# A change to a kernel

A Trainium2 kernel in Tile for eight cores. Each change is traced through the code before it is run; then its result is given, and at the end why.

## The inputs

From the reference program:

~~~python
D_MODEL = 1024
BATCH = 1
SEQ = 256
DEPTH = 2
N_MIXERS = 2
N_ATTN_LAYERS = (DEPTH + 1) // 2
N_RET_LAYERS = DEPTH // 2
NORM_EPS = 1e-6
N_NORMS = 6
D_FF = 2816
DILATED_GROUPS = ((128, 1), (512, 4), (2048, 16))
N_GROUPS = len(DILATED_GROUPS)
H_A = 16
DH_A = 64
D_A = H_A * DH_A
ATTN_IN_COLS = N_GROUPS * 3 * D_A
BLK = 64
NEG_INF = -1e30
NUM_BUCKETS = 32
REL_MAX_DISTANCE = 1024
H_R = 4
DK_R = D_MODEL // H_R
DV_R = 2 * D_MODEL // H_R
D_V = H_R * DV_R
RET_IN_COLS = 2 * H_R * DK_R + 3 * D_V
RET_CHUNK = 128
ROPE_BASE = 10000.0
kernel_name = "hybrid_dilated_attn_retention_macaron"
_drawn_inputs = setup_float32
def setup_float32(seed: int = 0) -> dict:
    key = jax.random.key(0)
    ks = jax.random.split(key, 12)
    f32 = jnp.float32
    x = jax.random.normal(ks[0], (BATCH, SEQ, D_MODEL), f32)
    norm_gains = 1.0 + 0.05 * jax.random.normal(ks[1], (DEPTH, N_NORMS, D_MODEL), f32)
    ffn_w_gate = jax.random.normal(ks[2], (DEPTH, 2, D_MODEL, D_FF), f32) * D_MODEL ** -0.5
    ffn_w_up = jax.random.normal(ks[3], (DEPTH, 2, D_MODEL, D_FF), f32) * D_MODEL ** -0.5
    ffn_w_down = jax.random.normal(ks[4], (DEPTH, 2, D_FF, D_MODEL), f32) * D_FF ** -0.5
    attn_w_in = jax.random.normal(ks[5], (N_ATTN_LAYERS, D_MODEL, ATTN_IN_COLS), f32) * D_MODEL ** -0.5
    attn_w_out = jax.random.normal(ks[6], (N_ATTN_LAYERS, D_A, D_MODEL), f32) * D_A ** -0.5
    rel_bias = 0.5 * jax.random.normal(ks[7], (N_GROUPS * H_A, NUM_BUCKETS), f32)
    ret_w_in = jax.random.normal(ks[8], (N_RET_LAYERS, D_MODEL, RET_IN_COLS), f32) * D_MODEL ** -0.5
    ret_w_out = jax.random.normal(ks[9], (N_RET_LAYERS, D_V, D_MODEL), f32) * D_V ** -0.5
    base = -(5.0 + jnp.arange(H_R, dtype=f32)) * math.log(2.0)
    ret_decay_logit = base[None, None, :] + 0.1 * jax.random.normal(ks[10], (N_RET_LAYERS, 2, H_R), f32)
    return {"x": x, "norm_gains": norm_gains, "ffn_w_gate": ffn_w_gate, "ffn_w_up": ffn_w_up,
            "ffn_w_down": ffn_w_down, "attn_w_in": attn_w_in, "attn_w_out": attn_w_out,
            "rel_bias": rel_bias, "ret_w_in": ret_w_in, "ret_w_out": ret_w_out,
            "ret_decay_logit": ret_decay_logit}
def setup_float32(seed=0):
    import zlib
    import numpy as np
    out = dict(_drawn_inputs(seed))
    spreads = {}
    factors = {}
    for name, (base, spread) in spreads.items():
        noise = np.random.default_rng([zlib.crc32(name.encode()), seed]).standard_normal(out[name].shape)
        drawn = base * np.exp(spread * noise) if base else spread * noise
        out[name] = __import__('jax').numpy.asarray(drawn.astype(out[name].dtype))
    for name, factor in factors.items():
        out[name] = (out[name] * factor).astype(out[name].dtype)
    return out
def setup_inputs():
    return {k: jnp.asarray(v).astype(jnp.bfloat16) for k, v in setup_float32(0).items()}
~~~

## The kernel

This version passes the check below.

~~~python
import math
import numpy as np
import concourse.bass as bass
import concourse.tile as tile
from concourse import mybir
G8 = [list(range(8))]
BF = mybir.dt.bfloat16
F32 = mybir.dt.float32
I32 = mybir.dt.int32
A = mybir.AluOpType
AF = mybir.ActivationFunctionType
AX = mybir.AxisListType
EPS = 1e-6
MAGIC = 1597463007.0
_C = (1.87625699, -1.25139632, 0.375139998)
CR = _C[2]
K0, K1 = _C[0] / CR, _C[1] / CR
D = 1024
FF = 352
CH = ((0, 128), (128, 128), (256, 96))
def input_shard_spec():
    c8 = ("core_a", "core_b", "hbm")
    return {
        "ffn_w_gate": (None, None, None, c8),
        "ffn_w_up": (None, None, None, c8),
        "ffn_w_down": (None, None, c8, None),
        "attn_w_out": (None, c8, None),
        "ret_w_out": (None, ("core_a", "core_b"), None),
        "ret_decay_logit": (None, None, ("core_a", "core_b")),
    }
def _bf16(a):
    import ml_dtypes
    return np.ascontiguousarray(np.asarray(a, dtype=np.float32).astype(ml_dtypes.bfloat16))
def _buckets(rel):
    half, max_exact = 16, 8
    n = np.abs(rel)
    large = max_exact + (np.log(np.maximum(n, 1) / max_exact) / np.log(1024 / max_exact) * (half - max_exact)).astype(
        np.int64
    )
    large = np.minimum(large, half - 1)
    return (rel > 0) * half + np.where(n < max_exact, n, large)
def _bias_table():
    variants = [(0, -1), (0, 0), (0, 1), (1, 0), (2, 0)]
    out = np.zeros((33, 5, 256), np.float32)
    dil = (1, 4, 16)
    for v, (g, sh) in enumerate(variants):
        for m in range(256):
            delta = 2 * (m - 127) + sh
            ok = delta % dil[g] == 0 and abs(delta) <= 64 * dil[g] and m < 255
            if ok:
                out[int(_buckets(np.array([delta]))[0]), v, m] = 1.0
            else:
                out[32, v, m] = -1e30
    return out
def _rope_tables():
    inv = 1.0 / (10000.0 ** np.linspace(0.0, 1.0, 128))
    inv = inv.astype(np.float32)
    out = np.zeros((2, 128, 2, 128), np.float32)
    for t in range(2):
        pos = (2 * np.arange(128) + t).astype(np.float32)
        ang = (inv[:, None] * pos[None, :]).astype(np.float32)
        out[t, :, 0] = np.cos(ang.astype(np.float64))
        out[t, :, 1] = np.sin(ang.astype(np.float64))
    return out
def _decay_tables():
    out = np.zeros((2, 128, 4, 2, 128), np.float32)
    j = np.arange(128)[:, None]
    i = np.arange(128)[None, :]
    for t in range(2):
        for s in range(2):
            diff = 2 * (i - j) + t - s
            out[t, :, 0, s] = np.maximum(diff, 0)
            out[t, :, 1, s] = (diff >= 0) / 16.0
            out[t, :, 2, s] = np.maximum(-diff, 0)
            out[t, :, 3, s] = (diff <= 0) / 16.0
    return out
def kernel(tc: tile.TileContext, ins: dict, outs: list) -> None:
    nc = tc.nc
    consts = dict(
        bias=nc.inline_tensor(_bf16(_bias_table().reshape(33, 1280)), name="bias_onehot"),
        rope=nc.inline_tensor(np.ascontiguousarray(_rope_tables().reshape(256, 256)), name="rope_tab"),
        decay=nc.inline_tensor(_bf16(_decay_tables().reshape(256, 1024)), name="decay_tab"),
        ident=nc.inline_tensor(
            _bf16(np.concatenate([np.eye(128), np.eye(128)[::-1]], axis=1)), name="ident_tab"
        ),
    )
    with (
        tc.sbuf_pool(name="wts", bufs=1) as wp,
        tc.sbuf_pool(name="wk", bufs=2) as wk,
        tc.psum_pool(name="ps", bufs=1) as ps,
        tc.tile_pool(name="dr", bufs=1, space=bass.MemoryType.DRAM) as dr,
        tc.manual_schedule(
            engines={
                mybir.EngineType.PE, mybir.EngineType.DVE, mybir.EngineType.Activation, mybir.EngineType.SP
            }
        ),
    ):
        _body(tc, ins, outs, consts, wp, wk, ps, dr)
def _body(tc, ins, outs, consts, wp, wk, ps, dr):
    nc = tc.nc
    PE, V, S, Gp, SY = nc.tensor, nc.vector, nc.scalar, nc.gpsimd, nc.sync
    pid = SY.partition_id()
    own_t = SY.snap(pid % 2)
    head = SY.snap(pid // 2)
    flight = []
    def ld(out, in_, depth=3):
        d = SY.dma_start(out=out, in_=in_)
        if len(flight) >= depth:
            tc.add_manual_dep(
                d.ins,
                flight[-depth],
                mybir.DependencyInfo(mybir.DependencyClass.Sync, mybir.DependencyReason.DATA),
                reason="loads in flight",
            )
        flight.append(d.ins.name)
    xin = wp.tile([128, 2, D], BF, name="xin")
    xsrc = ins["x"][0].rearrange("(i t) d -> i t d", t=2)
    ld(xin[:, 0], xsrc[:, 0], 9)
    idt = wp.tile([128, 256], BF, name="idt")
    ld(idt[:], consts["ident"][:, :], 9)
    ident, flip = idt[:, 0:128], idt[:, 128:256]
    dl = wp.tile([1, 2], BF, name="dl")
    ld(dl[:], ins["ret_decay_logit"][0].rearrange("a b -> b a"), 9)
    ld(xin[:, 1], xsrc[:, 1], 9)
    graw = wp.tile([128, 12, 8], BF, name="graw")
    gsrc = ins["norm_gains"].rearrange("l n (p k) -> p (l n) k", k=8)
    with nc.allow_non_contiguous_dma(reason="small gain table"):
        ld(graw[:, 0:1], gsrc[:, 0:1], 9)
    wg, wu, wd = {}, {}, {}
    queue = []
    def ldq(out, in_):
        queue.append((out, in_))
    def pump(n, after=None):
        for _ in range(min(n, len(queue))):
            out, in_ = queue.pop(0)
            d = SY.dma_start(out=out, in_=in_)
            if after is not None:
                tc.add_manual_dep(
                    d.ins,
                    after.ins.name,
                    mybir.DependencyInfo(mybir.DependencyClass.Sync, mybir.DependencyReason.DATA),
                    reason="loads follow an exchange",
                )
    def load_ffn(l, f, ld, extra=None):
        slot = l * 2 + f if l * f == 0 else 0
        g_ = wp.tile([128, 8, FF], BF, name=f"wg{l}{f}", tag=f"wg{slot}")
        u_ = wp.tile([128, 8, FF], BF, name=f"wu{l}{f}", tag=f"wu{slot}")
        d_ = wp.tile([128, 3, D], BF, name=f"wd{l}{f}", tag=f"wd{slot}")
        for dst, src in ((g_, ins["ffn_w_gate"]), (u_, ins["ffn_w_up"])):
            sv = src[l, f].rearrange("(p k) f -> p k f", k=8)
            for k in range(0, 8, 4):
                ld(dst[:, k : k + 4], sv[:, k : k + 4])
        if extra is not None:
            extra()
        ds_ = ins["ffn_w_down"][l, f]
        for c, (c0, n) in enumerate(CH):
            ld(d_[:n, c], ds_[c0 : c0 + n])
        wg[l, f], wu[l, f], wd[l, f] = g_, u_, d_
    xown = wp.tile([32, D], BF, name="xown")
    oh = wp.tile([33, 1280], BF, name="oh")
    rb = wp.tile([33, 3, 2], BF, name="rb")
    V.memset(rb[32:33], 1.0)
    def load_small():
        ld(xown[:], ins["x"][0, bass.ds(pid * 32, 32), :], 9)
        ld(oh[:], consts["bias"][:, :], 9)
        with nc.allow_non_contiguous_dma(reason="small tables"):
            for g in range(3):
                ld(rb[0:32, g], ins["rel_bias"][bass.ds(pid * 2 + 16 * g, 2), :].rearrange("r b -> b r"), 9)
            ld(graw[:, 1:12], gsrc[:, 1:12], 9)
    load_ffn(0, 0, lambda o, i: ld(o, i, 9), load_small)
    wqkv = wp.tile([128, 9, 8, 128], BF, name="wqkv")
    qsrc = ins["attn_w_in"][0].rearrange("(p k) (c f) -> p c k f", k=8, f=1024)
    for n, c in enumerate((1, 0, 4, 3, 7, 6, 2, 5, 8)):
        (ldq if n >= 5 else ld)(wqkv[:, c], qsrc[:, c, :, bass.ds(pid * 128, 128)])
    bias = wp.tile([128, 2, 6, 128], BF, name="bias")
    scr = dr.tile([10, 256], BF, name="scr")
    tbs = wp.tile([2, 5, 256], BF, name="tbs")
    wao = wp.tile([128, D], BF, name="wao")
    def queue_bias():
        for h in range(2):
            ldq(bias[:, h, 0:5], bass.AP(scr[:].tensor, scr[:].offset + h * 1280, [[1, 128], [256, 5], [1, 128]]))
    def queue_rest():
        ldq(wao[:], ins["attn_w_out"][0])
        load_ffn(0, 1, ldq)
        ldq(dtab[:], consts["decay"][bass.ds(own_t * 128, 128), :].rearrange("p (c s n) -> p c s n", c=4, s=2))
        load_ffn(1, 0, ldq)
        ldq(rtab[:], consts["rope"][:, :].rearrange("(t p) (c n) -> p t c n", t=2, c=2))
        ldq(rtq[:], consts["rope"][bass.ds(own_t * 128, 128), :].rearrange("p (c n) -> p c n", c=2))
        rsrc = ins["ret_w_in"][0].rearrange("(p k) f -> p k f", k=8)
        for t_, base, n in ((wrk, 1024, 256), (wrv, 2048, 512), (wrq, 0, 256), (wrf, 4096, 512), (wrb, 6144, 512)):
            step = 1024 // n
            for k in range(0, 8, step):
                ldq(t_[:, k : k + step], rsrc[:, k : k + step, bass.ds(head * n + base, n)])
        for c in range(4):
            ldq(wro[:, c], ins["ret_w_out"][0, c * 128 : c * 128 + 128])
        load_ffn(1, 1, ldq)
    rtab = wp.tile([128, 2, 2, 128], F32, name="rtab")
    rtq = wp.tile([128, 2, 128], F32, name="rtq")
    dtab = wp.tile([128, 4, 2, 128], BF, name="dtab")
    wrq = wp.tile([128, 8, 256], BF, name="wrq")
    wrk = wp.tile([128, 8, 256], BF, name="wrk")
    wrr = wp.tile([128, 3, 8, 512], BF, name="wrr")
    wrv, wrf, wrb = (wrr[:, i] for i in range(3))
    wro = wp.tile([128, 4, D], BF, name="wro")
    ones = wp.tile([128, 128], BF, name="ones")
    V.memset(ones[:], 1.0 / D)
    one = wp.tile([128, 128], BF, name="one")
    V.memset(one[:], 1.0)
    onesf = wp.tile([128, 128], F32, name="onesf")
    V.memset(onesf[:], 1.0)
    onef = onesf[0:1, 0:1]
    epsr = wp.tile([1, 128], F32, name="epsr")
    V.memset(epsr[:], EPS)
    onerow = onesf[0:1, 0:16]
    def warm(n):
        pw = ps.tile([128, 4, 128], F32, name="pw", tag="gu", bufs=3)
        for i in range(n):
            PE.matmul(
                pw[:], ones[:], ones[:].unsqueeze(1).to_broadcast([128, 4, 128]), start=(i == 0), stop=(i == n - 1)
            )
    def table(func, after):
        d = S.preload_act_table(func)
        if after is not None:
            tc.add_manual_dep(
                d.ins,
                after.ins.name,
                mybir.DependencyInfo(mybir.DependencyClass.NoSync, mybir.DependencyReason.DATA),
                reason="table order",
            )
    def newton(m, n, fill=()):
        fill = list(fill)
        def tmp(nm):
            return wk.tile([128, n], F32, name=nm, tag=f"{nm}_{n}")
        def gap():
            if fill:
                fill.pop(0)()
        y, a, z, p1, r = (tmp(x) for x in ("nw_y", "nw_a", "nw_z", "nw_p", "nw_r"))
        V.tensor_scalar(
            out=y[:].bitcast(I32), in0=m.bitcast(I32), scalar1=-0.5, scalar2=MAGIC, op0=A.mult, op1=A.add
        )
        V.tensor_tensor(out=a[:], in0=y[:], in1=y[:], op=A.mult)
        gap()
        V.tensor_tensor(out=z[:], in0=a[:], in1=m, op=A.mult)
        gap()
        V.scalar_tensor_tensor(out=p1[:], in0=z[:], scalar=K1, in1=z[:], op0=A.add, op1=A.mult)
        gap()
        V.scalar_tensor_tensor(out=r[:], in0=p1[:], scalar=K0, in1=y[:], op0=A.add, op1=A.mult)
        return r
    table(AF.Exp, None)
    warm(5)
    pdl = ps.tile([128, 2], F32, name="pdl", tag="st", bufs=2)
    PE.matmul(pdl[:], one[0:1, :], dl[:], start=True, stop=True)
    edl = wp.tile([128, 2], F32, name="edl")
    d = S.activation(out=edl[:], in_=pdl[:], func=AF.Exp)
    table(AF.Ln, d)
    lg = wp.tile([128, 2], F32, name="lg")
    d = S.activation(out=lg[:], in_=edl[:], func=AF.Ln, scale=-1.0, bias=1.0)
    gain = wp.tile([128, 12, 8], F32, name="gain")
    V.tensor_copy(gain[:, 0], graw[:, 0])
    def gb(l, n):
        return gain[:, l * 6 + n].unsqueeze(2)
    def gb2(l, n):
        return gain2[:, l * 6 + n].unsqueeze(2)
    def new_hm():
        return wk.tile([128, 2, 8, 128], BF, name="hm")
    def kj(hm, t, k):
        return hm[:, t].rearrange("p r (k j) -> p r k j", k=8)[:, :, k, :]
    def jk(hm, t, k):
        return hm[:, t].rearrange("p r (j k) -> p (r j) k", k=8)[:, :, k]
    hm0 = wk.tile([128, 8, 2, 128], BF, name="hm")
    for t in range(2):
        src = xin[:, t].rearrange("i (p k) -> i k p", k=8)
        for hf in range(2):
            tag, bufs = (("dn", 2), ("dn", 2), ("sm", 1), ("st", 2))[t * 2 + hf]
            pt = ps.tile([128, 4, 128], BF, name="pt", tag=tag, bufs=bufs)
            for k in range(4):
                PE.transpose(pt[:, k], src[:, hf * 4 + k], ident)
            if hf == 0:
                V.tensor_tensor(
                    out=hm0[:, 0:4, t], in0=pt[:], in1=gain[:, 0, 0:4].unsqueeze(2).to_broadcast([128, 4, 128]),
                    op=A.mult,
                )
            else:
                for k in range(4):
                    d = S.activation(
                        out=hm0[:, 4 + k, t], in_=pt[:, k], func=AF.Copy, scale=gain[:, 0, 4 + k : 5 + k]
                    )
        if t == 0:
            warm(2)
    ssq = wp.tile([128, 2], F32, name="ssq")
    xsq, xsq2 = (wrr[:, i, 0:2].rearrange("p a b -> p (a b)") for i in range(2))
    d = S.activation(out=xsq, in_=xin[:, 0], func=AF.Square, accum_out=ssq[:, 0:1])
    table(AF.Silu, d)
    V.scalar_tensor_tensor(
        out=xsq2, in0=xin[:, 1], scalar=1.0, in1=xin[:, 1], op0=A.mult, op1=A.mult, accum_out=ssq[:, 1:2]
    )
    ms0 = wp.tile([128, 2], F32, name="ms0")
    V.tensor_scalar(out=ms0[:], in0=ssq[:], scalar1=1.0 / D, scalar2=EPS, op0=A.mult, op1=A.add)
    r0 = newton(ms0[:], 2)
    r0d = wk.tile([128, 2, 128], F32, name="r0d", tag="f256", bufs=5)
    for t in range(2):
        V.tensor_scalar(out=r0d[:, t], in0=ident, scalar1=r0[:, t : t + 1], scalar2=None, op0=A.mult)
    for i, f in ((1, 0.5 * CR), (2, 1.0), (3, CR), (4, 1.0), (5, 0.5 * CR), (6, 1.0), (7, 0.5 * CR), (8, 1.0),
                 (9, CR), (10, 1.0), (11, 0.5 * CR)):
        Gp.tensor_scalar(out=gain[:, i], in0=graw[:, i], scalar1=f, scalar2=None, op0=A.mult)
    gain2 = wp.tile([128, 11, 8], F32, name="gain2")
    Gp.tensor_tensor(out=gain2[:], in0=gain[:, 0:11], in1=gain[:, 1:12], op=A.mult)
    def exchange(dst, src, stream, **how):
        with tc.collective(replica_groups=G8, shared_outs=[dst], sems=1, stream=stream) as cc:
            (sem,) = cc.sems
            inc = cc.remote_dma_broadcast_einops(dst, src, remote_sem=sem, **how)
            cc.wait_inc(sem, inc, acquire=[dst])
    def a2a(part, t):
        recv = wk.tile([128, 8, 128], BF, name=f"recv{t}", bufs=1)
        exchange(recv[:], part[:].rearrange("p s k j -> p s (k j)"), f"s{t}", rearrange="R p S f -> S p R f")
        return recv
    def ag(dst, src, stream):
        exchange(dst, src, stream, repeat="R p f -> S p R f")
    def evict_bank(pds, part, q, fn):
        o = part[:, :, q * 4 : q * 4 + 4, :].rearrange("p s k j -> p k s j")
        return fn(o, pds[q][:].rearrange("p k (s j) -> p k s j", s=8))
    def evict_part(pds, part):
        ev = []
        for q in range(2):
            o = part[:, :, q * 4 : q * 4 + 4, :].rearrange("p s k j -> p k s j")
            i = pds[q][:].rearrange("p k (s j) -> p k s j", s=8)
            ev.append(V.tensor_copy(o, i) if q == 0 else S.activation(out=o, in_=i, func=AF.Copy))
        return ev
    def new_pds():
        return [ps.tile([128, 4, 128], F32, name=f"pd{q}", tag="dn", bufs=2) for q in range(2)]
    xT = [None, None]
    def own_rows():
        pto = ps.tile([128, 8, 32], BF, name="pto", tag="st", bufs=2)
        osrc = xown[:].rearrange("r (p k) -> r k p", k=8)
        for k in range(8):
            PE.transpose(pto[:, k], osrc[:, k], ident[0:32, 0:32])
        for t in range(2):
            x_ = wk.tile([128, 8, 16], F32, name=f"xT{t}")
            V.tensor_copy(x_[:], pto[:].rearrange("p k (j t) -> p t k j", t=2)[:, t])
            xT[t] = x_
    B3 = [128, 8, 16]
    def mean_sq(src, t, eps):
        st = ps.tile([128, 16], F32, name="st", tag="st", bufs=2)
        PE.matmul(st[:], epsr[:], eps, start=True, stop=False)
        sq = wk.tile(B3, BF, name=f"sq{t}")
        S.activation(out=sq[:], in_=src, func=AF.Square)
        def mm():
            for k in range(8):
                PE.matmul(st[:], ones[:], sq[:, k], start=False, stop=(k == 7))
            return st
        return mm
    def residual_gain(t, pre):
        xg = wk.tile(B3, F32, name=f"xg{t}", bufs=1)
        Gp.tensor_tensor(out=xg[:], in0=xT[t][:], in1=gb(*pre).to_broadcast(B3), op=A.mult)
        return xg
    def chain(t, recv, slots, post, pre, m_prev, nxt, mixer=False, loads=0):
        hm, s, ms = nxt
        if pre is not None:
            xg = residual_gain(t, pre)
        sm = ps.tile(B3, F32, name="sm", tag="sm", bufs=1)
        for n, r in enumerate(slots):
            PE.matmul(
                sm[:], ident, recv[:, r].rearrange("p (k j) -> p k j", k=8),
                start=(n == 0), stop=(n == len(slots) - 1),
            )
        mm = mean_sq(sm[:], t, onerow if m_prev is None else m_prev[0:1, :])
        if pre is not None:
            hgg = wk.tile(B3, F32, name=f"hgg{t}", bufs=1)
            V.tensor_tensor(out=hgg[:], in0=sm[:], in1=gb2(*post).to_broadcast(B3), op=A.mult)
        hg = wk.tile(B3, F32, name=f"hg{t}", bufs=1)
        V.tensor_tensor(out=hg[:], in0=sm[:], in1=gb(*post).to_broadcast(B3), op=A.mult)
        fill = list((yield) or ())
        def gap():
            if fill:
                fill.pop(0)()
        st = mm()
        rs = newton(st[:], 16, fill[:3])
        fill = fill[3:]
        gap()
        rb_ = rs[:].unsqueeze(1).to_broadcast(B3)
        hr = wk.tile(B3, F32, name=f"hr{t}", bufs=1)
        x_ = wk.tile(B3, F32 if pre is not None else BF, name=f"xT{t}" if pre is not None else f"xo{t}")
        if pre is not None:
            hr2 = wk.tile(B3, F32, name=f"hr2{t}", bufs=1)
            V.tensor_tensor(out=hr2[:], in0=hgg[:], in1=rb_, op=A.mult)
            Gp.tensor_tensor(out=hr[:], in0=hg[:], in1=rb_, op=A.mult)
            gap()
            snd = wk.tile([128, 128], BF, name=f"snd{t}")
            so = snd[:].rearrange("p (j k) -> p k j", k=8) if mixer else snd[:].rearrange("p (k j) -> p k j", k=8)
            d = V.tensor_tensor(out=so, in0=hr2[:], in1=xg[:], op=A.add)
            ag(hm[:, t], snd[:], f"s{t}")
            pump(loads, d)
        while fill:
            gap()
        yield
        if pre is not None:
            Gp.tensor_tensor(out=x_[:], in0=hr[:], in1=xT[t][:], op=A.add)
        else:
            V.tensor_tensor(out=hr[:], in0=hg[:], in1=rb_, op=A.mult)
            V.tensor_tensor(out=x_[:], in0=hr[:], in1=xT[t][:], op=A.add)
        xT[t] = x_
        if pre is not None:
            mm2 = mean_sq(x_[:], t, onerow)
        yield
        if pre is not None:
            st2 = mm2()
        fill = yield
        if pre is not None:
            r2 = newton(st2[:], 16, fill or ())
            ag(s[:, t], r2[:], f"q{t}")
            S.copy(ms[t][:], st2[0:1, :])
        yield
    def run(gen):
        for _ in gen:
            pass
    def out_rows(t):
        row = wk.tile([16, 128, 8], BF, name="row")
        for hf in range(2):
            pr = ps.tile([16, 4, 128], BF, name="pr", tag="gu", bufs=3)
            for k in range(4):
                PE.transpose(pr[:, k], xT[t][:, hf * 4 + k], ident)
            o = row[:, :, hf * 4 : hf * 4 + 4].rearrange("r p k -> r k p")
            if hf == 0:
                V.tensor_copy(o, pr[:])
            else:
                S.activation(out=o, in_=pr[:], func=AF.Copy)
        big = (wqkv, wrr)[t][0:16].rearrange("p a b c -> p (a b c)")[:, 0 : 8 * D]
        every = big.rearrange("p (r d) -> p r d", r=8)
        ag(every, row[:].rearrange("r p k -> r (p k)"), f"s{t}")
        SY.dma_start(out=outs[0][0].rearrange("(r j t) d -> t j r d", r=8, t=2)[t], in_=every)
    def new_stage():
        return (
            new_hm(),
            wk.tile([128, 2, 8, 16], F32, name="sall"),
            [wk.tile([1, 16], F32, name=f"ms{t}") for t in range(2)],
        )
    def gate_up(l, f, t, stage):
        hm, s, _ = stage
        h = wk.tile([128, 3, 128], BF, name=f"h{t}")
        sb = s[:, t].rearrange("p r j -> p (r j)")
        pgs, sls = {}, {}
        def mm(c, which):
            c0, n = CH[c]
            if which == 0:
                pgs[c] = ps.tile([128, 2, 128], F32, name="pg", tag="gu", bufs=3)
            w_ = (wg, wu)[which][l, f]
            for k in range(8):
                PE.matmul(pgs[c][:n, which], w_[:, k, c0 : c0 + n], kj(hm, t, k), start=(k == 0), stop=(k == 7))
        def gs(c):
            n = CH[c][1]
            gs_ = wk.tile([128, 128], F32, name="gs", tag="gs", bufs=3)
            V.tensor_tensor(out=gs_[:n], in0=pgs[c][:n, 0], in1=sb[:n], op=A.mult)
            sls[c] = wk.tile([128, 128], BF, name="sl", tag="sl", bufs=3)
            S.activation(out=sls[c][:n], in_=gs_[:n], func=AF.Silu, scale=CR)
        def hh(c):
            n = CH[c][1]
            V.tensor_tensor(out=h[:n, c], in0=pgs[c][:n, 1], in1=sls[c][:n], op=A.mult)
        return mm, gs, hh, h
    def down_mm(pds, l, f, h, c):
        c0, n = CH[c]
        wv = wd[l, f][:n, c].rearrange("q (p k) -> q k p", k=8)
        for kk in range(8):
            PE.matmul(
                pds[kk // 4][:, kk % 4], wv[:, kk], h[:n, c],
                start=(c == 0 and kk % 4 == 0), stop=(c == 2 and kk % 4 == 3),
            )
    def down_out(pds, t, loads):
        part = wk.tile([128, 8, 8, 16], BF, name=f"part{t}", bufs=1)
        ev = evict_part(pds, part)
        recv = a2a(part, t)
        pump(loads, ev[-1])
        return recv
    def down(l, f, t, h, loads=0):
        pds = new_pds()
        for c in range(3):
            down_mm(pds, l, f, h, c)
        return down_out(pds, t, loads)
    def half(l, f, t, stage, other, loads):
        mm, gs, hh, h = gate_up(l, f, t, stage)
        order = [(c, w_) for c in range(3) for w_ in range(2)]
        for u in order[:3]:
            mm(*u)
        next(other)
        mm(*order[3])
        def last():
            mm(*order[4])
            mm(*order[5])
            gs(2)
        other.send([lambda: gs(0), lambda: gs(1), lambda: hh(0), last, lambda: hh(1), lambda: hh(2)])
        pds = new_pds()
        down_mm(pds, l, f, h, 0)
        next(other)
        down_mm(pds, l, f, h, 1)
        next(other)
        down_mm(pds, l, f, h, 2)
        part = wk.tile([128, 8, 8, 16], BF, name=f"part{t}", bufs=1)
        evict_bank(pds, part, 0, S.copy)
        ev = evict_bank(pds, part, 1, S.copy)
        recv = a2a(part, t)
        pump(loads, ev)
        next(other)
        return recv
    def ffn(l, f, stage, p1, post, pre, mixer=False, loads=0, out_rows=None):
        nxt = new_stage() if pre is not None else (None, None, None)
        rc0 = half(l, f, 0, stage, p1, loads)
        n0 = chain(0, rc0, range(8), post, pre, stage[2][0], nxt, mixer, loads)
        rc1 = half(l, f, 1, stage, n0, loads)
        if out_rows is not None:
            out_rows(0)
        n1 = chain(1, rc1, range(8), post, pre, stage[2][1], nxt, mixer, loads)
        return nxt, n1
    stage0 = new_stage()
    stage = new_stage()
    s0 = stage0[1][:].rearrange("p t r j -> p (t r j)")
    pgs = [ps.tile([128, 2, 256], F32, name="pg0", tag="gu", bufs=3) for _ in CH]
    for k in range(8):
        for c, (c0, n) in enumerate(CH):
            PE.matmul(
                pgs[c][:n, 0], wg[0, 0][:, k, c0 : c0 + n], hm0[:, k].rearrange("p t n -> p (t n)"),
                start=(k == 0), stop=(k == 7),
            )
    prs = ps.tile([128, 256], F32, name="prs", tag="st", bufs=2)
    hh = wk.tile([128, 3, 2, 128], BF, name="hh", bufs=1)
    pus = []
    for c, (c0, n) in enumerate(CH):
        pu = ps.tile([128, 256], F32, name="pu", tag=("dn", "dn", "sm")[c], bufs=(2, 2, 1)[c])
        for k in range(8):
            PE.matmul(
                pu[:n], wu[0, 0][:, k, c0 : c0 + n], hm0[:, k].rearrange("p t n -> p (t n)"),
                start=(k == 0), stop=(k == 7),
            )
        pus.append(pu)
        if c == 0:
            PE.matmul(prs[:], onesf[:], r0d[:].rearrange("p t n -> p (t n)"), start=True, stop=True)
            V.tensor_copy(s0, prs[:])
    sl0 = []
    for c, (c0, n) in enumerate(CH):
        gs = wk.tile([128, 256], F32, name="gs0", tag="f256", bufs=5)
        V.tensor_tensor(out=gs[:n], in0=pgs[c][:n, 0], in1=s0[:n], op=A.mult)
        sl = wk.tile([128, 256], BF, name="sl0", bufs=3)
        dsl = S.activation(out=sl[:n], in_=gs[:n], func=AF.Silu, scale=CR)
        sl0.append(sl)
    for c, (c0, n) in enumerate(CH):
        V.tensor_tensor(out=hh[:n, c].rearrange("p t n -> p (t n)"), in0=pus[c][:n], in1=sl0[c][:n], op=A.mult)
    own_rows()
    for g, v0, nv in ((0, 0, 2), (0, 2, 1), (1, 3, 1), (2, 4, 1)):
        pb = ps.tile([2, 512], F32, name="pb", tag="gu", bufs=3)
        PE.matmul(pb[:, : nv * 256], rb[:, g], oh[:, v0 * 256 : (v0 + nv) * 256], start=True, stop=True)
        S.activation(
            out=tbs[:, v0 : v0 + nv], in_=pb[:, : nv * 256].rearrange("p (v m) -> p v m", v=nv), func=AF.Copy
        )
    table(AF.Exp, dsl)
    mms = [mean_sq(xT[t][:], t, onerow) for t in range(2)]
    SY.dma_start(out=scr[:].rearrange("(h v) m -> h v m", h=2), in_=tbs[:])
    queue_bias()
    queue_rest()
    rc0 = down(0, 0, 0, hh[:, :, 0], 1)
    for t in range(2):
        st2 = mms[t]()
        S.copy(stage0[2][t][:], st2[0:1, :])
    n0 = chain(0, rc0, range(8), (0, 1), (0, 2), stage0[2][0], stage, True, 1)
    rc1 = down(0, 0, 1, hh[:, :, 1], 1)
    p1 = chain(1, rc1, range(8), (0, 1), (0, 2), stage0[2][1], stage, True, 1)
    next(n0)
    run(n0)
    hm, s, ms = stage
    qT = wp.tile([128, 3, 2, 128], BF, name="qT")
    kT = wp.tile([128, 3, 2, 128], BF, name="kT")
    vv = wp.tile([128, 2, 384], BF, name="vv")
    def s_column(row):
        pc = ps.tile([128, 1], F32, name="pc", tag="st", bufs=2)
        PE.matmul(pc[:], row, onef, start=True, stop=True)
        sc_ = wk.tile([128, 1], F32, name="scol", bufs=4)
        V.tensor_scalar(out=sc_[:], in0=pc[:], scalar1=CR, scalar2=None, op0=A.mult)
        return sc_
    def qk(t, g, tag, bufs):
        st_ = s[:, t].rearrange("p r j -> p (r j)")
        pq = ps.tile([128, 2, 128], F32, name="pq", tag=tag, bufs=bufs)
        for w_ in (1, 0):
            for k in range(8):
                PE.matmul(pq[:, w_], wqkv[:, g * 3 + w_, k], jk(hm, t, k), start=(k == 0), stop=(k == 7))
        def ev(w_):
            V.scalar_tensor_tensor(
                out=(kT if w_ else qT)[:, g, t], in0=pq[:, w_], scalar=CR if w_ else 0.125 * CR, in1=st_,
                op0=A.mult, op1=A.mult,
            )
        return [lambda: ev(1), lambda: ev(0)]
    def values(t):
        pv = ps.tile([128, 3, 128], F32, name="pv", tag="dn", bufs=2)
        for g in range(3):
            for k in range(8):
                PE.matmul(
                    pv[:, g], jk(hm, t, k), wqkv[:, g * 3 + 2, k], start=(g == 0 and k == 0), stop=(g == 2 and k == 7)
                )
        scol = s_column(s[0:1, t].rearrange("p r j -> p (r j)"))
        return S.activation(out=vv[:, t], in_=pv[:].rearrange("p g f -> p (g f)"), func=AF.Copy, scale=scol[:])
    diags, pTs, pds_ = {}, {}, {}
    def bias_of(t, h, c):
        return bias[:, h, (1, 2, 3, 4)[c] if t == 0 else (0, 1, 3, 4)[c]]
    KT = ((0, 0), (0, 1), (1, None), (2, None))
    def scores(t, h):
        hs_ = slice(h * 64, h * 64 + 64)
        sc = ps.tile([128, 4, 128], F32, name="sc", tag="gu", bufs=3)
        if t == 0:
            PE.matmul(sc[:], flip, bias[:, h, 1:5], start=True, stop=False)
        else:
            bv = bias[:, h].rearrange("p (a b) n -> p a (b n)", a=2)[:, :, 0:256]
            PE.matmul(sc[:].rearrange("p (a b) n -> p a (b n)", a=2), flip, bv, start=True, stop=False)
        PE.matmul(sc[:, 0:2], qT[hs_, 0, t], kT[hs_, 0], start=False, stop=False)
        PE.matmul(sc[:, 2], qT[hs_, 1, t], kT[hs_, 1, t], start=False, stop=False)
        PE.matmul(sc[:, 3], qT[hs_, 2, t], kT[hs_, 2, t], start=False, stop=True)
        nm = wk.tile([128, 1], F32, name="nm", bufs=4)
        V.reduce_max(out=nm[:], in_=sc[:].rearrange("p a b -> p (a b)"), axis=AX.X)
        dg = wk.tile([128, 128], BF, name="dg", bufs=4)
        V.tensor_scalar(out=dg[:], in0=ident, scalar1=nm[:], scalar2=-1.0, op0=A.mult, op1=A.mult)
        diags[t, h] = dg
    def scores_t(t, h):
        hs_ = slice(h * 64, h * 64 + 64)
        sc = ps.tile([128, 4, 128], F32, name="sct", tag="gu", bufs=3)
        for c, (g, kt) in enumerate(KT):
            PE.matmul(sc[:, c], bias_of(t, h, c), flip, start=(c == 0), stop=False)
            PE.matmul(sc[:, c], kT[hs_, g, t if kt is None else kt], qT[hs_, g, t], start=False, stop=False)
        pds_[t, h] = sc
    def probs(t, h):
        sc = pds_[t, h]
        PE.matmul(sc[:], one[:], diags[t, h][:].unsqueeze(1).to_broadcast([128, 4, 128]), start=False, stop=True)
        pT = wk.tile([128, 4, 128], BF, name="pT", tag="b512", bufs=8)
        d = S.activation(
            out=pT[:].rearrange("p a b -> p (a b)"), in_=sc[:].rearrange("p a b -> p (a b)"), func=AF.Exp
        )
        pTs[t, h] = pT
        return d
    pos = {}
    def weighted(t, h):
        if h == 0:
            pos[t] = ps.tile([128, 2, 128], F32, name="po", tag="dn", bufs=2)
        hs_ = slice(h * 64, h * 64 + 64)
        for c in range(4):
            PE.matmul(pos[t][hs_, 1], one[:, 0:64], pTs[t, h][:, c], start=(c == 0), stop=False)
        for c, (g, kt) in enumerate(KT):
            PE.matmul(
                pos[t][hs_, 0], vv[:, t if kt is None else kt, g * 128 + h * 64 : g * 128 + h * 64 + 64],
                pTs[t, h][:, c], start=False, stop=(c == 3),
            )
        if h == 1:
            rec = wk.tile([128, 128], F32, name="rec")
            V.reciprocal(out=rec[:], in_=pos[t][:, 1])
            V.tensor_tensor(out=oT[:, t], in0=pos[t][:, 0], in1=rec[:], op=A.mult)
    def out_proj(t):
        part = wk.tile([128, 8, 8, 16], BF, name=f"part{t}", bufs=1)
        pds = [ps.tile([128, 4, 128], F32, name=f"pda{q}", tag="gu", bufs=3) for q in range(2)]
        wv = wao[:].rearrange("q (p k) -> q k p", k=8)
        for kk in range(8):
            PE.matmul(pds[kk // 4][:, kk % 4], wv[:, kk], oT[:, t], start=True, stop=True)
        ev = evict_part(pds, part)
        r = a2a(part, t)
        pump(2, ev[-1])
        return r, ev[-1]
    oT = wp.tile([128, 2, 128], BF, name="oT")
    nxt = new_stage()
    next(p1)
    e0 = qk(0, 0, "gu", 3)
    next(p1)
    e1 = qk(0, 1, "gu", 3)
    for e in e0:
        e()
    next(p1)
    e2 = qk(0, 2, "gu", 3)
    for e in e1:
        e()
    next(p1)
    next(p1)
    for e in e2:
        e()
    vev = values(0)
    pump(10, vev)
    def now(ev):
        for e in ev:
            e()
    now(qk(1, 0, "dn", 2))
    scores(0, 0)
    now(qk(1, 1, "dn", 2))
    scores(0, 1)
    scores_t(0, 0)
    now(qk(1, 2, "dn", 2))
    probs(0, 0)
    scores_t(0, 1)
    values(1)
    probs(0, 1)
    scores(1, 0)
    weighted(0, 0)
    scores(1, 1)
    scores_t(1, 0)
    weighted(0, 1)
    probs(1, 0)
    scores_t(1, 1)
    rc0, _ = out_proj(0)
    n0 = chain(0, rc0, range(8), (0, 3), (0, 4), None, nxt, loads=2)
    probs(1, 1)
    weighted(1, 0)
    weighted(1, 1)
    rc1, dev = out_proj(1)
    p1 = chain(1, rc1, range(8), (0, 3), (0, 4), None, nxt, loads=2)
    next(n0)
    next(n0)
    dmask = wp.tile([128, 2, 2, 128], F32, name="dmask")
    for dd in range(2):
        ex = wk.tile([128, 2, 128], F32, name="ex", tag="f256", bufs=5)
        dex = S.activation(out=ex[:], in_=dtab[:, 2 * dd], func=AF.Exp, scale=lg[:, dd : dd + 1])
        V.tensor_tensor(out=dmask[:, dd], in0=ex[:], in1=dtab[:, 2 * dd + 1], op=A.mult)
    table(AF.Silu, dex)
    run(n0)
    stage = nxt
    stage, p1 = ffn(0, 1, stage, p1, (0, 5), (1, 0), loads=3)
    stage, p1 = ffn(1, 0, stage, p1, (1, 1), (1, 2), True, loads=3)
    hm, s, ms = stage
    rkT = wp.tile([128, 2, 2, 128], BF, name="rkT")
    rqT = wp.tile([128, 2, 128], BF, name="rqT")
    rv = wp.tile([128, 2, 512], BF, name="rv")
    T2 = [128, 2, 128]
    def rope(pk, tab, scale, out):
        ts_ = wk.tile(T2, F32, name="rt", tag="f256", bufs=5)
        V.tensor_tensor(out=ts_[:], in0=tab, in1=scale.unsqueeze(1).to_broadcast(T2), op=A.mult)
        a_ = wk.tile(T2, F32, name="ra", tag="f256", bufs=5)
        V.tensor_tensor(out=a_[:], in0=pk[:], in1=ts_[:, 0].unsqueeze(1).to_broadcast(T2), op=A.mult)
        b_ = wk.tile(T2, F32, name="rb_", tag="f256", bufs=5)
        V.tensor_tensor(out=b_[:], in0=pk[:], in1=ts_[:, 1].unsqueeze(1).to_broadcast(T2), op=A.mult)
        V.tensor_tensor(out=out[0], in0=a_[:, 0], in1=b_[:, 1], op=A.subtract)
        V.tensor_tensor(out=out[1], in0=b_[:, 0], in1=a_[:, 1], op=A.add)
    def key(t, c, pk):
        for k in range(8):
            PE.matmul(pk[:, c], wrk[:, k, c * 128 : c * 128 + 128], jk(hm, t, k), start=(k == 0), stop=(k == 7))
    def value(t):
        pv = ps.tile([128, 512], F32, name="prv", tag="dn", bufs=2)
        for k in range(8):
            PE.matmul(pv[:], jk(hm, t, k), wrv[:, k], start=(k == 0), stop=(k == 7))
        return pv
    def value_out(t, pv):
        scol = s_column(s[0:1, t].rearrange("p r j -> p (r j)"))
        S.activation(out=rv[:, t], in_=pv[:], func=AF.Copy, scale=scol[:])
    pidv = V.partition_id()
    ot = V.snap(pidv % 2)
    next(p1)
    pk = ps.tile(T2, F32, name="pk", tag="gu", bufs=3)
    key(0, 0, pk)
    next(p1)
    key(0, 1, pk)
    next(p1)
    pv = value(0)
    run(p1)
    rope(pk, rtab[:, 0], s[:, 0].rearrange("p r j -> p (r j)"), [rkT[:, c, 0] for c in range(2)])
    value_out(0, pv)
    hmo = wp.tile([128, 8, 128], BF, name="hmo")
    V.tensor_copy(hmo[:].unsqueeze(1), hm[:, bass.ds(ot, 1)])
    def hmo_k(k):
        return hmo[:].rearrange("p r (j k) -> p (r j) k", k=8)[:, :, k]
    pk = ps.tile(T2, F32, name="pk", tag="gu", bufs=3)
    key(1, 0, pk)
    key(1, 1, pk)
    pq = ps.tile(T2, F32, name="prq", tag="gu", bufs=3)
    for c in range(2):
        for k in range(8):
            PE.matmul(pq[:, c], wrq[:, k, c * 128 : c * 128 + 128], hmo_k(k), start=(k == 0), stop=(k == 7))
    so = wp.tile([128, 8, 16], F32, name="so")
    V.tensor_copy(so[:].unsqueeze(1), s[:, bass.ds(ot, 1)])
    rope(pk, rtab[:, 1], s[:, 1].rearrange("p r j -> p (r j)"), [rkT[:, c, 1] for c in range(2)])
    rope(pq, rtq[:], so[:].rearrange("p r j -> p (r j)"), [rqT[:, c] for c in range(2)])
    pv = value(1)
    value_out(1, pv)
    scol = s_column(so[0:1].rearrange("p r j -> p (r j)"))
    sg = [wk.tile([128, 512], BF, name=f"sg{dd}", tag="b512", bufs=8) for dd in range(2)]
    def gate(dd, w_):
        for hf in range(2):
            pg = ps.tile([128, 256], F32, name="prg", tag="gu", bufs=3)
            for k in range(8):
                PE.matmul(pg[:], hmo_k(k), w_[:, k, hf * 256 : hf * 256 + 256], start=(k == 0), stop=(k == 7))
            S.activation(out=sg[dd][:, hf * 256 : hf * 256 + 256], in_=pg[:], func=AF.Silu, scale=scol[:])
    gate(0, wrf)
    pS = ps.tile(T2, F32, name="pS", tag="gu", bufs=3)
    for s_i in range(2):
        for c in range(2):
            PE.matmul(pS[:, s_i], rkT[:, c, s_i], rqT[:, c], start=(c == 0), stop=(c == 1))
    ams = []
    for dd in range(2):
        am = wk.tile(T2, BF, name="am")
        V.tensor_tensor(out=am[:], in0=pS[:], in1=dmask[:, dd], op=A.mult)
        ams.append(am)
    pys = []
    mv = wp.tile([128, 2, 2], F32, name="mv")
    for dd in range(2):
        py = ps.tile([128, 512], F32, name="py", tag="dn", bufs=2)
        for s_i in range(2):
            PE.matmul(py[:], ams[dd][:, s_i], rv[:, s_i], start=(s_i == 0), stop=(s_i == 1))
        bs = wk.tile([128, 6], F32, name="bs")
        V.bn_stats(out=bs[:], in_=py[:])
        V.bn_aggr(out=mv[:, dd], in_=bs[:])
        pys.append(py)
    gate(1, wrb)
    mvar = wp.tile([128, 2], F32, name="mvar")
    V.tensor_scalar(out=mvar[:], in0=mv[:, :, 1], scalar1=EPS, scalar2=None, op0=A.add)
    rr = newton(mvar[:], 2)
    rs2 = wp.tile([128, 2], F32, name="rs2")
    V.tensor_scalar(out=rs2[:], in0=rr[:], scalar1=CR, scalar2=None, op0=A.mult)
    yn = []
    for dd in range(2):
        y_ = wk.tile([128, 512], BF, name="yn", tag="b512", bufs=8)
        V.tensor_scalar(
            out=y_[:], in0=pys[dd][:], scalar1=mv[:, dd, 0:1], scalar2=rs2[:, dd : dd + 1],
            op0=A.subtract, op1=A.mult,
        )
        yn.append(y_)
    zz = [wk.tile([128, 512], BF, name=f"zz{dd}", tag="b512", bufs=8) for dd in range(2)]
    for dd in range(2):
        for hf in range(2):
            sl_ = slice(hf * 256, hf * 256 + 256)
            V.tensor_tensor(out=zz[dd][:, sl_], in0=yn[dd][:, sl_], in1=sg[dd][:, sl_], op=A.mult)
    yT = wp.tile([128, 4, 128], BF, name="yT")
    for hf in range(2):
        pT = ps.tile([128, 2, 128], F32, name="pyT", tag="dn", bufs=2)
        for c in range(2):
            cc_ = slice((hf * 2 + c) * 128, (hf * 2 + c) * 128 + 128)
            for dd in range(2):
                PE.matmul(pT[:, c], zz[dd][:, cc_], ident, start=(dd == 0), stop=(dd == 1))
        if hf == 0:
            V.tensor_copy(yT[:, 0:2], pT[:])
        else:
            S.activation(out=yT[:, 2:4], in_=pT[:], func=AF.Copy)
    part = wk.tile([128, 8, 8, 16], BF, name="part0", bufs=1)
    pds = new_pds()
    for kk in range(8):
        for c in range(4):
            wv = wro[:, c].rearrange("q (p k) -> q k p", k=8)
            PE.matmul(pds[kk // 4][:, kk % 4], wv[:, kk], yT[:, c], start=(c == 0), stop=(c == 3))
    ev = evict_part(pds, part)
    recv = a2a(part, 0)
    pump(99, ev[-1])
    nxt = new_stage()
    n0 = chain(0, recv, [2 * hh for hh in range(4)], (1, 3), (1, 4), None, nxt)
    p1 = chain(1, recv, [2 * hh + 1 for hh in range(4)], (1, 3), (1, 4), None, nxt)
    run(n0)
    _, p1 = ffn(1, 1, nxt, p1, (1, 5), None, out_rows=out_rows)
    run(p1)
    out_rows(1)
~~~

## The check

Each version is built for the chip and then run in the instruction-level simulator with its race detector on. The run must end, and the outputs must be finite and agree with the reference within bounds. A version can fail by a data race, a semaphore race, a deadlock, NaN or inf, wrong values, a read of memory that it has not written, or a refusal by the build. The simulator fills memory that was never written with NaN and refuses most reads of bytes that still belong to an earlier tile. Tile gives a tile its slot at its first write; tiles of one tag take their slots in the order in which the code first writes them, while other ready work may be reordered; a deadlock over slots is found when the kernel is built. The race detector takes semaphore waits and drains, with what follows from them, as order. Queue order serves between TensorE's matmuls and transposes, except in the row-tile case below; on another engine it does not order a compute instruction's write after an earlier compute instruction's read, whatever the distance. It also counts as data races, when nothing orders them, two engines on one PSUM bank and 32-partition quadrant, reads included; two matmuls from different row tiles of one tiling mode into one bank and quadrant; and two Pool instructions in which different Q7 cores both read or both write the same 16 partitions, the cores being counted from each operand's start partition. A wait on an engine's compute instruction covers its earlier compute instructions. Most reads of SBUF or PSUM bytes last written under another tensor's name are refused, padding included.

## Change 1, to the kernel above

~~~diff
--- before.py
+++ after.py
@@ -353,7 +353,7 @@
         xg = wk.tile(B3, F32, name=f"xg{t}", bufs=1)
         Gp.tensor_tensor(out=xg[:], in0=xT[t][:], in1=gb(*pre).to_broadcast(B3), op=A.mult)
         return xg
-    def chain(t, recv, slots, post, pre, m_prev, nxt, mixer=False, loads=0):
+    def chain(t, recv, slots, post, pre, m_prev, nxt, mixer=False, loads=(0, 0)):
         hm, s, ms = nxt
         if pre is not None:
             xg = residual_gain(t, pre)
@@ -369,11 +369,14 @@
             V.tensor_tensor(out=hgg[:], in0=sm[:], in1=gb2(*post).to_broadcast(B3), op=A.mult)
         hg = wk.tile(B3, F32, name=f"hg{t}", bufs=1)
         V.tensor_tensor(out=hg[:], in0=sm[:], in1=gb(*post).to_broadcast(B3), op=A.mult)
-        fill = list((yield) or ())
+        pe_work, fill = (yield) or (None, ())
+        fill = list(fill)
         def gap():
             if fill:
                 fill.pop(0)()
         st = mm()
+        if pe_work is not None:
+            pe_work()
         rs = newton(st[:], 16, fill[:3])
         fill = fill[3:]
         gap()
@@ -389,7 +392,7 @@
             so = snd[:].rearrange("p (j k) -> p k j", k=8) if mixer else snd[:].rearrange("p (k j) -> p k j", k=8)
             d = V.tensor_tensor(out=so, in0=hr2[:], in1=xg[:], op=A.add)
             ag(hm[:, t], snd[:], f"s{t}")
-            pump(loads, d)
+            pump(loads[0], d)
         while fill:
             gap()
         yield
@@ -439,12 +442,12 @@
         h = wk.tile([128, 3, 128], BF, name=f"h{t}")
         sb = s[:, t].rearrange("p r j -> p (r j)")
         pgs, sls = {}, {}
-        def mm(c, which):
+        def mm(c, which, ks=range(8)):
             c0, n = CH[c]
-            if which == 0:
+            if which == 0 and ks[0] == 0:
                 pgs[c] = ps.tile([128, 2, 128], F32, name="pg", tag="gu", bufs=3)
             w_ = (wg, wu)[which][l, f]
-            for k in range(8):
+            for k in ks:
                 PE.matmul(pgs[c][:n, which], w_[:, k, c0 : c0 + n], kj(hm, t, k), start=(k == 0), stop=(k == 7))
         def gs(c):
             n = CH[c][1]
@@ -481,12 +484,13 @@
         for u in order[:3]:
             mm(*u)
         next(other)
-        mm(*order[3])
+        mm(*order[3], range(4))
         def last():
+            mm(*order[3], range(4, 8))
             mm(*order[4])
             mm(*order[5])
-            gs(2)
-        other.send([lambda: gs(0), lambda: gs(1), lambda: hh(0), last, lambda: hh(1), lambda: hh(2)])
+        other.send((last, [lambda: gs(0), lambda: gs(1), lambda: hh(0), lambda: gs(2), lambda: hh(1)]))
+        hh(2)
         pds = new_pds()
         down_mm(pds, l, f, h, 0)
         next(other)
@@ -497,10 +501,10 @@
         evict_bank(pds, part, 0, S.copy)
         ev = evict_bank(pds, part, 1, S.copy)
         recv = a2a(part, t)
-        pump(loads, ev)
+        pump(loads[1], ev)
         next(other)
         return recv
-    def ffn(l, f, stage, p1, post, pre, mixer=False, loads=0, out_rows=None):
+    def ffn(l, f, stage, p1, post, pre, mixer=False, loads=(0, 0), out_rows=None):
         nxt = new_stage() if pre is not None else (None, None, None)
         rc0 = half(l, f, 0, stage, p1, loads)
         n0 = chain(0, rc0, range(8), post, pre, stage[2][0], nxt, mixer, loads)
@@ -558,9 +562,9 @@
     for t in range(2):
         st2 = mms[t]()
         S.copy(stage0[2][t][:], st2[0:1, :])
-    n0 = chain(0, rc0, range(8), (0, 1), (0, 2), stage0[2][0], stage, True, 1)
+    n0 = chain(0, rc0, range(8), (0, 1), (0, 2), stage0[2][0], stage, True, (1, 1))
     rc1 = down(0, 0, 1, hh[:, :, 1], 1)
-    p1 = chain(1, rc1, range(8), (0, 1), (0, 2), stage0[2][1], stage, True, 1)
+    p1 = chain(1, rc1, range(8), (0, 1), (0, 2), stage0[2][1], stage, True, (1, 1))
     next(n0)
     run(n0)
     hm, s, ms = stage
@@ -673,7 +677,7 @@
     for e in e2:
         e()
     vev = values(0)
-    pump(10, vev)
+    pump(14, vev)
     def now(ev):
         for e in ev:
             e()
@@ -695,12 +699,12 @@
     probs(1, 0)
     scores_t(1, 1)
     rc0, _ = out_proj(0)
-    n0 = chain(0, rc0, range(8), (0, 3), (0, 4), None, nxt, loads=2)
+    n0 = chain(0, rc0, range(8), (0, 3), (0, 4), None, nxt, loads=(1, 3))
     probs(1, 1)
     weighted(1, 0)
     weighted(1, 1)
     rc1, dev = out_proj(1)
-    p1 = chain(1, rc1, range(8), (0, 3), (0, 4), None, nxt, loads=2)
+    p1 = chain(1, rc1, range(8), (0, 3), (0, 4), None, nxt, loads=(1, 3))
     next(n0)
     next(n0)
     dmask = wp.tile([128, 2, 2, 128], F32, name="dmask")
@@ -711,8 +715,8 @@
     table(AF.Silu, dex)
     run(n0)
     stage = nxt
-    stage, p1 = ffn(0, 1, stage, p1, (0, 5), (1, 0), loads=3)
-    stage, p1 = ffn(1, 0, stage, p1, (1, 1), (1, 2), True, loads=3)
+    stage, p1 = ffn(0, 1, stage, p1, (0, 5), (1, 0), loads=(1, 3))
+    stage, p1 = ffn(1, 0, stage, p1, (1, 1), (1, 2), True, loads=(1, 3))
     hm, s, ms = stage
     rkT = wp.tile([128, 2, 2, 128], BF, name="rkT")
     rqT = wp.tile([128, 2, 128], BF, name="rqT")
@@ -737,7 +741,7 @@
         return pv
     def value_out(t, pv):
         scol = s_column(s[0:1, t].rearrange("p r j -> p (r j)"))
-        S.activation(out=rv[:, t], in_=pv[:], func=AF.Copy, scale=scol[:])
+        return S.activation(out=rv[:, t], in_=pv[:], func=AF.Copy, scale=scol[:])
     pidv = V.partition_id()
     ot = V.snap(pidv % 2)
     next(p1)
@@ -749,7 +753,7 @@
     pv = value(0)
     run(p1)
     rope(pk, rtab[:, 0], s[:, 0].rearrange("p r j -> p (r j)"), [rkT[:, c, 0] for c in range(2)])
-    value_out(0, pv)
+    pump(10, value_out(0, pv))
     hmo = wp.tile([128, 8, 128], BF, name="hmo")
     V.tensor_copy(hmo[:].unsqueeze(1), hm[:, bass.ds(ot, 1)])
     def hmo_k(k):
~~~

### Trace

1. The hunks in order.
 - `chain` signature: `loads` becomes a pair.
 - First yield: receives `(pe_work, fill)`; `pe_work()` runs after `st = mm()`. This touches PSUM tags `gu` and `st`.
 - `pump(loads[0], d)` in `chain`.
 - `mm(c, which, ks)`: `pgs[c]` is created only when `ks[0] == 0`.
 - `half`: unit `order[3]` splits into k 0–3 and 4–7; `last` moves to `pe_work`; the fill list shrinks to five; `hh(2)` follows the send.
 - `half` pumps `loads[1]`; `ffn` defaults to a pair.
 - Call sites: `(1, 1)`, `(1, 3)`, `pump(14, vev)`.
 - `value_out` returns its instruction, and `pump(10, value_out(0, pv))` is new. These move DMA issue for every queued weight.

2. Does every resumption suit the new yield? `next(...)` makes `(yield)` None, so `(None, ())` is unpacked and `pe_work` is skipped. That covers `run(n0)`, the attention `next(p1)` calls and the retention ones. `half` does `next`, then `send((last, [...]))`, then three `next` calls: five resumptions for five yields. The later `fill = yield` still gets None and uses `fill or ()`. The generator is never started with a send, because `next(other)` precedes it.

3. Is any `loads` still an integer where it is indexed? The two `(0, 0)` chains get `(1, 1)`. The attention chains and both middle `ffn` calls get `(1, 3)`. The retention chains and the last `ffn` take the default `(0, 0)`. `down(..., 1)` passes an integer to `down_out`, which uses `pump(loads, ev[-1])` unindexed. All consistent.

4. The split accumulation. `order` is (0,0),(0,1),(1,0),(1,1),(2,0),(2,1). The first three run whole. `mm(1,1,range(4))` emits k=0 with start and k=1..3. Then the send emits the eight `ones` matmuls into `st`. `last` emits (1,1) with k=4..7, `stop` at 7, then (2,0) and (2,1). Could anything clear the open group's bits? Per the Trainium skill's PSUM page, a start matmul clears the whole 2 KiB bank on its quadrants. Between k=3 and k=4 only `PE.matmul(st[:], ones[:], sq[:, k], start=False, ...)` runs, and `st` is a tile in another bank. The start matmul on `st` is in `mean_sq`, reached by the earlier `next(other)`. The gate columns of the same bank were already finished, and their data survives the bit clear. The sum is intact.

5. Does `pgs` stay correct with `ks`? For which=1 no tile is made; for (2,0) the default range has `ks[0] == 0`, so it is made once. `range(4, 8)` with which=1 reuses `pgs[1]`.

6. Bank sharing between DVE and PE. The emitted order in the send is: PE k 4–7 and chunk 2, then `newton`: y, a, gs(0), z, gs(1), p1, hh(0), r. Then `gap()` gives gs(2), the tensor pair hr2/hr, then hh(1), then `snd`. Does `gs(1)` read `pgs[1][:,0]` while PE writes `pgs[1][:,1]`? The second half of (1,1) is now traced before `gs(1)`, and the same-tensor bank tracking makes the read wait. `gs(2)` and `hh(2)` come after (2,1). No engine pair on a bank is left unordered.

7. Do all six elementwise pieces run before `down_mm`? Five are in the list: newton takes three, the two gaps take the rest. With `pre` None the second gap is absent, but `while fill` drains hh(1) before the second yield. `hh(2)` follows the send, before `down_mm(pds, l, f, h, 2)`. `h[:n, 2]` is written before it is read.

8. Slots. Tag `gu` has 3: pgs[0], pgs[1] and pgs[2] are live together. pgs[2] is now first written before `gs(0)`, so could it wait on a release that sits behind it? It needs the third-from-last earlier tenant: in ffn(0,1) that is one of sct/pda, read by Act or DVE lines traced earlier; in a following half it is the previous pgs[2], whose last reader hh(2) precedes that half; in ffn(1,1) it is a pS/prg tile, also consumed earlier. Tags `gs` and `sl` have 3 slots; gs(0), gs(1), gs(2) take one each, and the previous half's readers come earlier on DVE and Act. No cycle forms.

9. Engine cycle check. DVE y and z need `st`, whose matmuls precede `last` on PE. `last` needs `hm`, weights and a free bank, none from later DVE work. hh(0) needs sl0, Act needs gs(0), both already traced. Act's Square for `sq` comes earlier. This order is closed.

10. Queue arithmetic. Items: wqkv columns 6,2,5,8 are 1–4; bias 5–6; wao 7; ffn(0,1) 8–14; dtab 15; ffn(1,0) 16–22; rtab 23; rtq 24; wrk 25–26; wrv 27–30; wrq 31–32; wrf 33–36; wrb 37–40; wro 41–44; ffn(1,1) 45–51.
 Pumps: two `down` calls 2, n0 3, p1 4, before `values(0)`, which reads 2, 5, 8. The `qk(0,2)` column 6 is item 1. `pump(14)` reaches 18, the two out_proj 22, n0 23. dtab (15) is read after that. ffn(0,1): p1 24, half 27, n0 28, half 31. ffn(1,0): 32, 35, 36, 39; its weights ended at 22.

11. Retention with fewer early loads: is any weight read before its DMA is issued? `key(0,0)` runs at 39, wrk being 25–26. The second `next(p1)` gives 40, so wrv, wrq, wrf and wrb are all in. `pump(10)` reaches 50, including wro; `pump(99)` adds item 51, the last wd chunk of ffn(1,1), before `half(1,1)`. Every read follows its write in code order.

12. Can the new SP wait on `value_out(0)` stall a needed exchange? That Act copy needs `pv`, `s[:,0]` and the DVE `scol` after the first `rope`; none needs items 41–51. The p1 exchanges were traced before, the last of them by `run(p1)`. Items 45–50 refill the slot-0 tags, whose ffn(0,0) readers ended long ago. The extra four loads at `pump(14)` are dtab and slot-2 buffers, first tenants.

13. Operands: the matmul pieces, DVE and Act forms keep their shapes; only order changes. No new SBUF or PSUM tile appears.

14. Weighing. No fault was followed to a failure. The riskiest new access is the open group in `pgs[1]`, interrupted by the `st` matmuls; `mm(*order[3], range(4, 8))` resumes it in an untouched bank, traced before `gs(1)` reads. The forecast is a pass.

Verdict before the run: it passes the check (chance of passing: 91 in 100).

### Result

The version passed the check.

## Why change 1 passed

A near version read memory that it had not written, or went out of bounds:

~~~text
concourse.bass_interp.WorkerFailure: Worker process crashed during simulation: 1 (exit code 1), 2 (exit code 1), 3 (exit code 1), 4 (exit code 1), 5 (exit code 1), 6 (exit code 1), 7 (exit code 1), 8 (exit code 1)
Worker 1 raised RuntimeError: Attempt to read data for sbuf tensor wro_154 (id: 26) accessed memory that's uninitialized
(The other workers' errors are in this exception's `raised`, and on stderr.)
~~~

From that version to this one:

~~~diff
--- before.py
+++ after.py
@@ -742,5 +742,5 @@
     def value_out(t, pv):
         scol = s_column(s[0:1, t].rearrange("p r j -> p (r j)"))
-        S.activation(out=rv[:, t], in_=pv[:], func=AF.Copy, scale=scol[:])
+        return S.activation(out=rv[:, t], in_=pv[:], func=AF.Copy, scale=scol[:])
     pidv = V.partition_id()
     ot = V.snap(pidv % 2)
@@ -754,5 +754,5 @@
     run(p1)
     rope(pk, rtab[:, 0], s[:, 0].rearrange("p r j -> p (r j)"), [rkT[:, c, 0] for c in range(2)])
-    value_out(0, pv)
+    pump(10, value_out(0, pv))
     hmo = wp.tile([128, 8, 128], BF, name="hmo")
     V.tensor_copy(hmo[:].unsqueeze(1), hm[:, bass.ds(ot, 1)])
~~~

The easiest place to break is the load budget: a queued weight is loaded only once a `pump` issues its DMA, and a read traced before that `pump` does not depend on that DMA's write. `queue` holds 51 items; the four `wro` pieces are items 41 to 44.

Counting this version: 4 items are issued before `vev = values(0)`, 18 after `pump(14, vev)`, 22 after both `out_proj` calls, 23 after `n0`. The two `ffn` calls with `loads=(1, 3)` add 1+3+1+3 each, the first 1 coming from the `p1` passed in: 31 after `ffn(0, 1, ...)`, 39 after `ffn(1, 0, ...)`. The retention `p1` adds one: 40, exactly the end of `wrb`. `pump(10, value_out(0, pv))` then reaches 50, covering `wro` before `PE.matmul(pds[kk // 4][:, kk % 4], wv[:, kk], yT[:, c], ...)`.

The near version has a bare `value_out(0, pv)`. Its count stays at 40, and the next issue, `pump(99, ev[-1])`, stands after the matmuls that read `wro`. Its message names that tensor: `wro_154` "accessed memory that's uninitialized". The returned activation matters only as the instruction those ten loads follow.

The kernel before the change was protected by `loads=3`, which had issued 46 items by the second retention `next(p1)`. The rule comes from the check; the counts come from the code.

On a chip. No chip run of this version is shown, and a pass in the simulator leaves that open.

The trace in hindsight. Steps 10 and 11 decided it: their counts 39, 40 and 50 recount correctly, and step 11 names `wro` as covered by `pump(10)`. One step is false. Step 1: "These move DMA issue for every queued weight". Items 1 to 14 keep their places, since 4 are still issued before `values(0)` and both `pump(10, vev)` and `pump(14, vev)` reach at least 14.

The last step ranked another access as riskiest; the near version's run broke at the `wro` load, which step 11 had already closed. The pass settles step 12's doubt about the added wait on SP in this simulator only.

To carry over. When a change lowers how many queued loads each call issues, recount the running total at every first read of a queued weight, and check that the `pump` reaching it stands before that read in the code.
